# Hybrid transformer layer: block attention, mLSTM and gated feed-forward network

A Trainium2 kernel in Tile, and a series of changes to it. Each change is traced through the code, then its result is given.

The kernel first runs projections, block attention and an mLSTM over weight units that `split_unit` (for the first four, the opening loop) splits into high and low F32R halves, and each block of a product with a unit is three matmuls of such halves. The feed-forward part then walks `ITEMS`: `gc_run` and `gu_main` form Winograd-style gated products from seven "bq" tiles, and the "ds" items multiply the hidden operands in `hb` by the down weights. Its weights are mostly loaded into "R" tiles, split (except the gu items' W11, whose halves go to "A" tiles) into "W" tiles by `gc_prep`, `gu_prep` and `ds_prep`, and read by TensorE into the PSUM tags "mm", "S" and "acc". Activations sit in tags "A" (one S-wide plane) and "A4" (four planes). The framework makes the semaphores; slots of each tag go out in the code order of first writes, while `at` sets priorities from `plan`.

## The inputs

The reference program's inputs, by name, type and shape:

~~~text
x: float32 [1, 512, 1024]
norm_mix_g: float32 [1, 1024]
w_in: float32 [1, 1024, 5640]
conv_w: float32 [1, 4, 1024]
b_igate: float32 [1, 4]
b_fgate: float32 [1, 4]
mlstm_norm_g: float32 [1, 512]
w_proj_a: float32 [1, 512, 1024]
w_proj_b: float32 [1, 512, 1024]
w_out: float32 [1, 1024, 1024]
norm_ffn_g: float32 [1, 1024]
w_gate_up: float32 [1, 1024, 5632]
w_down: float32 [1, 2816, 1024]
norm_final_g: float32 [1024]
~~~

## The kernel

This version passes the check below. Parts that the changes do not touch are left out, as marked.

~~~python
from contextlib import ExitStack
import numpy as np
import concourse.bass as bass
import concourse.tile as tile
from concourse import mybir
from concourse._compat import with_exitstack
F32 = mybir.dt.float32
F32R = mybir.dt.float32r
BF16 = mybir.dt.bfloat16
AF = mybir.ActivationFunctionType
ALU = mybir.AluOpType
AX = mybir.AxisListType.X
P = 128
S = 512
D = 1024
KT = D // P
AH = 8
BH = 4
DFF = 2816
FT = DFF // P
EPS = 1e-6
NEG = -1e30
NEGM = -3e38
SETS = {AF.Exp: 6, AF.Ln: 6, AF.Silu: 18, AF.Sigmoid: 2}
QA, KA, VA, QKB, VB, OB, IB, FB, GA, GB = 0, 512, 1024, 1536, 2560, 3072, 3584, 3588, 3592, 4616
G1, G2, G3, CV, MG, GBIAS = 0, 8, 16, 24, 56, 60
NV = 61
NWARM = 9
C_ID, C_TRI, C_HM, C_MM = 0, 128, 256, 260
NC_ = C_MM + 128
RS = [slice(0, 512), slice(512, 896), slice(896, 1280), slice(1280, 1792)]
RW = 1792
KR = [(0, slice(0, 512)), (1, slice(0, 384)), (2, slice(0, 256)), (2, slice(256, 384))]
WO = (0, 4, 1, 5, 2, 6, 3, 7)
FEAT = np.array([256 * a + 32 * WO.index(m) + j for m in range(KT) for a in range(4) for j in range(32)])
def _unit_order():
    u = []
    u += [("q", 0), ("q", 1), ("k", 0), ("k", 1), ("q", 2), ("q", 3)]
    u += [("va", 0), ("va", 1), ("va", 2), ("va", 3), ("k", 2), ("k", 3)]
    u += [("ob", 0), ("ob", 1)]
    u += [("vb", i) for i in range(4)]
    for h in (0, 2):
        u += [("qkb", h), ("qkb", 4 + h), ("qkb", h + 1), ("qkb", 5 + h)]
    u += [("ob", 2), ("ob", 3)]
    u += [("ga", m) for m in range(8)]
    u += [("gb", m) for m in range(8)]
    u += [("p", m) for m in range(8)]
    u += [("wo", m) for m in WO]
    return u
UNITS = _unit_order()
NGEN = len(UNITS)
NG = 5
H_OFF, L_OFF, S_OFF, U_OFF, E_OFF, O_OFF, D_OFF, S4_OFF, R_OFF, RD_OFF = 1800, 800, 3800, 0, 3000, 1500, 1500, 10000, 1440, 1360
GH, GL, GS, GLD, BLD, HLD = 5000, 4000, 6500, 16000, 16000, 16000
PRE = 120
ITEMS = [("gc", 0)]
for _j in range(1, NG):
    ITEMS += [("gc", _j), ("ds", _j - 1)]
ITEMS += [("gu", _j) for _j in range(4 * NG, FT)] + [("ds", NG - 1)]
@with_exitstack
def hybrid_layer_kernel(ctx: ExitStack, tc, xT, wall, wgc, wgu, wds, wdl, g3v, vecs, wgates, consts, rope, out):
    nc = tc.nc
    V, A, T = nc.vector, nc.scalar, nc.tensor
    NA, NA4, NR, NW = 33, 9, 8, 10
    NX = 2
    cst = ctx.enter_context(tc.tile_pool(name="cst", bufs=1))
    act = ctx.enter_context(tc.tile_pool(name="act", bufs=NA))
    sm = ctx.enter_context(tc.tile_pool(name="sm", bufs=6))
    psum = ctx.enter_context(tc.tile_pool(name="ps", bufs=2, space=bass.MemoryType.PSUM))
    dram = ctx.enter_context(tc.tile_pool(name="dr", bufs=1, space=bass.MemoryType.DRAM))
    cnt = [0]
    def nm(p="t"):
        cnt[0] += 1
        return f"{p}{cnt[0]}"
    def slot(dt=F32, name="a"):
        return act.tile([P, S], dt, name=nm(name), tag="A")
    def slot4(dt=F32, name="f"):
        return act.tile([P, 4, S], dt, name=nm(name), tag="A4", bufs=NA4)
    def blk(dt=F32, name="b", raw=False):
        t = dict(tag="R", bufs=NR) if raw else dict(tag="W", bufs=NW)
        return act.tile([P, 2 * S], dt, name=nm(name), **t)
    def blk2(dt=F32, name="b", raw=False):
        return blk(dt, name, raw).rearrange("p (x c) -> p x c", x=2)
    def mmb():
        return psum.tile([P, S], F32, name=nm("mm"), tag="mm", bufs=3)
    def sb():
        return psum.tile([P, S], F32, name=nm("s"), tag="S", bufs=3)
    def accb():
        return psum.tile([P, S], F32, name=nm("acc"), tag="acc", bufs=2)
    def small(shape, name="sm", dt=F32):
        return sm.tile(shape, dt, name=nm(name), tag="sm%d" % shape[-1])
    f = lambda t: t.bitcast(F32)
    ph = {"set": None, "load": None, "ins": [], "manual": True}
    raw_ins = lambda i: getattr(i, "ins", i)
    def table(set_id):
        if ph["set"] == set_id:
            return
        with ExitStack() as es:
            for i in ph["ins"]:
                es.enter_context(tc.issue_after(i))
            ld = A.add_instruction(
                mybir.InstLoadActFuncSet(name=nc.get_next_instruction_name(), act_func_set_id=set_id)
            )
        ph.update(set=set_id, load=raw_ins(ld), ins=[])
    def act_(out_, in_, func, **kw):
        if func not in SETS:
            return A.activation(out_, in_, func, **kw)
        table(SETS[func])
        if ph["manual"]:
            return A.activation(out_, in_, func, **kw)
        with tc.issue_after(ph["load"]):
            i = A.activation(out_, in_, func, **kw)
        ph["ins"].append(raw_ins(i))
        return i
    def split_hl(src, name="h", dst=None):
        h, l = dst or (slot(F32R, name + "h"), slot(F32R, name + "l"))
        act_(h, src, AF.Copy)
        V.tensor_tensor(l, src, f(h), op=ALU.subtract)
        return h, l
    quads = {}
    def pair4(key, i):
        if i % 2 == 0:
            quads[key] = slot4(F32R, key)
        o = 2 * (i % 2)
        return quads[key][:, o, :], quads[key][:, o + 1, :]
    raw = {}
    whl = {}
    wstate = {"pair": 0, "split": 0}
    NU = len(UNITS)
    LOOK = 2
    def load_pair():
        p = wstate["pair"]
        if p * 2 >= NU:
            return
        for u in (2 * p, 2 * p + 1):
            raw[u] = blk(name="raw", raw=True)
            nc.sync.dma_start(raw[u], wall[u])
        wstate["pair"] += 1
    def split_unit():
        u = wstate["split"]
        wstate["split"] += 1
        whl[u] = split_hl(raw.pop(u), dst=(blk(F32R, "wh"), blk(F32R, "wl")))
        if u % 2 == 1:
            load_pair() if u < NGEN - 4 else st["load"](1)
    def mm3(ps, wh, wl, wk, rh, rl, start, stop):
        n = len(wk)
        for j, k in enumerate(wk):
            c = slice(k * P, (k + 1) * P)
            T.matmul(ps, wh[:, c], rh[j], start=start and j == 0, stop=False)
            T.matmul(ps, wl[:, c], rh[j], start=False, stop=False)
            T.matmul(ps, wh[:, c], rl[j], start=False, stop=stop and j == n - 1)
    man = ExitStack()
    man.enter_context(tc.manual_schedule())
    warm = cst.tile([P, 1], F32, name="warm")
# ... lines 155 to 157 left out
    zero = cst.tile([P, S], BF16, name="zero")
# ... lines 159 to 162 left out
    vec = cst.tile([P, NV], F32, name="vec")
    nc.scalar.dma_start(vec, vecs)
    t0 = [slot4(name="raw0") for _ in range(2)]
    xs = [slot(name="x") for _ in range(KT)]
    for k in range(KT):
        for j in (0, 2) if k == 0 else (0,):
            c = slice(j * P, (j + 2) * P if k == 0 else S)
            nc.sync.dma_start(t0[k // 4][:, k % 4, c], wall[k // 2, :, (k % 2) * S : (k % 2 + 1) * S][:, c])
            if j == 0:
                nc.sync.dma_start(xs[k], xT[k])
    wstate["pair"] = 2
    wstate["split"] = 4
    load_pair()
    con = cst.tile([P, NC_], F32, name="con")
    nc.sync.dma_start(con, consts)
    gw = slot(name="gw").rearrange("p (k c) -> p k c", c=64)
    nc.sync.dma_start(gw, wgates)
    cosr, sinr = slot(name="cos"), slot(name="sin")
    nc.sync.dma_start(cosr, rope[0])
    nc.sync.dma_start(sinr, rope[1])
    col = lambda i: vec[:, i : i + 1]
    ident = con[:, C_ID : C_ID + P]
    ones = cst.tile([P, P], F32, name="ones")
    V.memset(ones, 1.0)
    epsc = cst.tile([P, 1], F32, name="epsc")
    V.memset(epsc, EPS)
    onesr = cst.tile([P, P], F32R, name="onesr")
# ... lines 190 to 194 left out
    def add_sq(key, src, k):
        if k == 0:
            ssum[key] = slot(name="sq")
            act_(ssum[key], src, AF.Square)
            return
        s = slot(name="sq")
        act_(s, src, AF.Square)
        V.tensor_tensor(ssum[key], ssum[key], s, op=ALU.add)
    gws = []
    def split_gw():
        for j in range(2):
            t = slot(F32R, "gws").rearrange("p (k x c) -> p k x c", k=4, x=2)
            split_hl(gw[:, 4 * j : 4 * j + 4, :], dst=(t[:, :, 0, :], t[:, :, 1, :]))
            gws.extend(t[:, k] for k in range(4))
# ... lines 209 to 244 left out
    mask2 = cst.tile([P, 2 * P], F32, name="mask2")
# ... lines 246 to 248 left out
    def newton(r, v, new):
        t = new()
        V.tensor_tensor(t, r, r, op=ALU.mult)
        V.scalar_tensor_tensor(t, t, -0.5, v, op0=ALU.mult, op1=ALU.mult)
        V.scalar_tensor_tensor(t, t, 1.5, r, op0=ALU.add, op1=ALU.mult)
        return t
    def columns(row, dst, n=1):
        d = dram.tile([n, S], F32, name=nm("row"))
        nc.gpsimd.dma_start(d, row)
        for h in range(n):
            nc.gpsimd.dma_start(dst[:, :, h], d[h].rearrange("(j p) -> p j", p=P))
    def rstd_rows(ssq, ones, c=slice(0, S)):
        n = c.stop - c.start
        ps = sb()
        for j, q in enumerate(ssq):
            T.matmul(ps[:, :n], ones, q[:, c], start=j == 0, stop=j == len(ssq) - 1)
        v, r = slot(name="v")[:, :n], slot(name="r")[:, :n]
        act_(r, ps[:, :n], AF.Ln, scale=1.0 / D, bias=epsc)
        V.tensor_scalar(v, ps[:, :n], 1.0 / D, EPS, op0=ALU.mult, op1=ALU.add)
        act_(r, r, AF.Exp, scale=-0.5)
        return newton(r, v, lambda: slot(name="rn")[:, :n])
    bulk = []
    def advance(n=1):
        for _ in range(n):
            while bulk:
                try:
                    next(bulk[0])
                    break
                except StopIteration:
                    bulk.pop(0)
    def drain(g=None):
        while bulk and (g is None or g in bulk):
            advance()
    def add(g):
        bulk.append(g)
        return g
    def fill(n=1, mid=None):
        for _ in range(n):
            u = pos[0]
            if u >= len(UNITS):
                if mid:
                    mid()
                return
            while wstate["split"] <= min(u + LOOK, NGEN - 1):
                split_unit()
            pos[0] += 1
            kind, i = UNITS[u]
            g = run[kind](i, *whl.pop(u))
            next(g, None)
            if mid:
                mid()
            for _ in g:
                pass
    run = {}
    ctxd = {}
    def proj(wh, wl):
        ps = mmb()
        mm3(ps, wh, wl, range(8), uh, ul, True, True)
        return ps
    st = {}
    def run_qk(kind):
        def fn(i, wh, wl):
            ps = proj(wh, wl)
            yield
            z = slot(name="z")
            act_(z, ps, AF.Copy)
            zqk[(kind, i)] = z
        return fn
# ... lines 317 to 321 left out
    def rope_group(kind, g):
# ... lines 323 to 333 left out
        sd = dram.tile([4, P, S], F32, name=nm("sd"))
# ... lines 335 to 358 left out
    def gate_group(g):
# ... lines 360 to 367 left out
        vb = cst.tile([P, 2, 4], F32, name=nm("vb"))
# ... lines 369 to 375 left out
        def products(ps, t, units):
            c = slice(t * P, (t + 1) * P)
            for j, (wh, wl) in units:
                for e in range(2):
                    k = 2 * j + e
                    h, l = wh[:, S * e : S * e + S], wl[:, S * e : S * e + S]
                    T.matmul(ps, uh[k][:, c], h, start=k == 0, stop=False)
                    T.matmul(ps, uh[k][:, c], l, start=False, stop=False)
                    T.matmul(ps, ul[k][:, c], h, start=False, stop=k == KT - 1)
# ... lines 385 to 421 left out
    def flush():
        for _ in range(len(pend)):
            pend.pop(0)()
    conv = {}
    qkm = {}
    def run_qkb(i, wh, wl):
        ps = proj(wh, wl)
        yield
        z = slot(name="zc")
        V.tensor_tensor(z, ps, rb, op=ALU.mult)
        add(conv_taps(i, z))
    def conv_taps(i, z):
        a = slot(name="cv")
        w = lambda j: col(CV + 4 * i + j)
        V.tensor_scalar(a, z, w(3), None, op0=ALU.mult)
        for s_ in (1, 2, 3):
            V.scalar_tensor_tensor(
                a[:, s_:], z[:, : S - s_], w(3 - s_), a[:, s_:], op0=ALU.mult, op1=ALU.add
            )
        conv[i] = a
        yield
# ... lines 443 to 455 left out
    def run_g(kind):
        def fn(i, wh, wl):
            ps = proj(wh, wl)
            yield
            z = slot(name=kind)
            if kind == "ob" and i >= 2:
                act_(z, ps, AF.Copy)
            else:
                V.tensor_tensor(z, ps, rb, op=ALU.mult)
            gz[(kind, i)] = z
        return fn
# ... lines 467 to 485 left out
    h1d = dram.tile([4, P, D], F32, name="h1d")
    ng2 = cst.tile([P, KT], F32, name="ng2")
    def load_xr():
        m = WO[len(xr)]
        t = act.tile([P, S], F32, name=nm("xr"), tag="X", bufs=NX)
        nc.sync.dma_start(t, xT[m])
        xr.append(t)
    bq = {}
    ut = {}
    HS = S // 2
    def bop(o, k):
        if o < 6:
            t = bq[(o // 2, k // 2)].rearrange("p x c -> p (x c)")
            b = 1024 * (k % 2) + HS * (o % 2)
            return t[:, b : b + HS], t[:, b + 512 : b + 512 + HS]
        t = bq[(3, 0)][:, k, :]
        return t[:, 0:HS], t[:, HS:S]
    def bpair(q, k):
        if (q, k // 2) not in bq:
            bq[(q, k // 2)] = slot4(F32R, "bq")
        t = bq[(q, k // 2)]
        return t[:, 2 * (k % 2), :], t[:, 2 * (k % 2) + 1, :]
# ... lines 508 to 560 left out
    def wpair():
        return blk2(F32R, "w"), blk2(F32R, "w")
    def gu_load(i):
# ... lines 564 to 568 left out
        nc.gpsimd.dma_start(s13, wgu[i][:, 512:1536].rearrange("p (x c) -> p x c", x=2), accum_op=ALU.add)
        r = blk2(name="raw", raw=True)
        nc.sync.dma_start(r, wgu[i].rearrange("p (x c) -> p x c", x=4)[:, 1:4:2])
        sw["gu", 4 * NG + i] = {"w11": w11, "r": r, "s13": s13}
    def gc_load(c, w):
        g = sw.setdefault(("gc", c), {})
        x, add_ = {"W11": (2, None), "S1": (0, 1), "W12": (3, None), "S3": (0, 2), "W22": (1, None)}[w]
        g["raw", w] = [blk(name="raw", raw=True) for _ in range(2)]
        for j, t in enumerate(g["raw", w]):
            nc.sync.dma_start(t, wgc[c, x][:, j * D : j * D + D])
        for j, t in enumerate(g["raw", w]):
            if add_:
                nc.gpsimd.dma_start(t, wgc[c, add_][:, j * D : j * D + D], accum_op=ALU.add)
    clock = {"at": {}, "end": 0}
    def plan():
        t = 0
        LONG = {"W12": 4, "LAST": 1, "W22": 4, "S4": 5}
        seq = [(ITEMS[0], "W11")]
        for j, x in enumerate(ITEMS):
            if j == len(ITEMS) - 1:
                seq += [(x, w) for w in ("S1", "S2", "W12", "S3", "LAST", "W22", "S4")]
                continue
            y = ITEMS[j + 1]
            seq += [(x, w) for w in (("S2", "S1") if x[0] == "gu" else ("S1", "S2")) + ("W12", "S3")]
            if x[0] == "gu" or y[0] == "gu":
                seq += [(y, "W11"), (x, "S4"), (x, "W22")]
            else:
                seq += [(x, "S4"), (x, "W22"), (y, "W11")]
        for x, w in seq:
            clock["at"][x, w] = t
            if x == ITEMS[-1]:
                t += 1360 * LONG.get(w, 2)
            else:
                t += {"gc": 5440, "gu": 1440, "ds": 2720}[x[0]]
        clock["end"] = t
    def at(key, w, off=0):
        t = clock["at"][key, w] + off
        tc.cur_priority = clock["base"] + (t if t > 0 else t // PRE)
    def gu_prep(i):
        key = ("gu", i)
        g = sw[key]
        r, s13, w11 = g["r"], g["s13"], g["w11"]
        def hl(w, src, dst):
            at(key, w, -H_OFF)
            act_(dst[0], src, AF.Copy)
            at(key, w, -L_OFF)
            V.tensor_tensor(dst[1], src, f(dst[0]), op=ALU.subtract)
            return dst
        g["W11"] = hl("W11", w11, (slot(F32R, "w11h"), slot(F32R, "w11l")))
        h, l = hl("S1", s13, wpair())
        g["S1"], g["S3"] = (h[:, 0, :], l[:, 0, :]), (h[:, 1, :], l[:, 1, :])
        at(key, "S2", -S_OFF)
        V.tensor_tensor(s13[:, 0, :], s13[:, 0, :], w11, op=ALU.add)
        V.tensor_tensor(s13[:, 1, :], s13[:, 0, :], r[:, 1], op=ALU.add)
        h, l = hl("S2", s13, wpair())
        g["S2"], g["S4"] = (h[:, 0, :], l[:, 0, :]), (h[:, 1, :], l[:, 1, :])
        h, l = hl("W12", r, wpair())
        g["W22"], g["W12"] = (h[:, 0, :], l[:, 0, :]), (h[:, 1, :], l[:, 1, :])
    GC_W = ("W11", "S1", "S2", "W12", "S3", "S4", "W22")
    def gc_prep(c):
        key = ("gc", c)
        g = sw[key]
        raw_ = lambda w: g["raw", w]
        for w in GC_W:
            src = raw_({"S2": "S1", "S4": "S1"}.get(w, w))
            g[w] = []
            for j, t in enumerate(src):
                h, l = blk(F32R, "w"), blk(F32R, "w")
                at(key, w, 2720 * j - GH)
                act_(h, t, AF.Copy)
                at(key, w, 2720 * j - GL)
                V.tensor_tensor(l, t, f(h), op=ALU.subtract)
                g[w].append((h, l))
            for n, a in (("S1", "W11"), ("S2", "W12")):
                if w != ("S1" if n == "S1" else "W12"):
                    continue
                for j in range(2):
                    at(key, "S2" if n == "S1" else "S3", 2720 * j - GS)
                    V.tensor_tensor(raw_("S1")[j], raw_("S1")[j], raw_(a)[j], op=ALU.add)
    def gc_run(c):
        key = ("gc", c)
        g = sw.pop(key)
        two = range(2)
        def product(ps, w, o, first=False):
            for j, (wh, wl) in enumerate(g[w]):
                for t in two:
                    at(key, w, 2720 * j + 1360 * t)
                    q = slice(t, HS, 2)
                    for e in range(2):
                        k = 2 * j + e
                        bh, bl = (b[:, q] for b in bop(o, k))
                        d = slice(e * S, (e + 1) * S)
                        T.matmul(ps[t], bh, wh[:, d], start=first and k == 0, stop=False, skip_group_check=not first)
                        T.matmul(ps[t], bh, wl[:, d], start=False, stop=False, skip_group_check=not first)
                        T.matmul(ps[t], bl, wh[:, d], start=False, stop=k == 3, skip_group_check=not first)
        def done(w, t):
            at(key, w, 4080 + 1360 * t)
        def copies(ps, w, name):
            r = []
            for t in two:
                done(w, t)
                r.append(slot(name=name))
                act_(r[t], ps[t], AF.Copy)
            return r
        X = [mmb() for _ in two]
        product(X, "W11", 0, first=True)
        a = copies(X, "W11", "ga")
        Z = [sb() for _ in two]
        product(Z, "S1", 1, first=True)
        x3 = copies(Z, "S1", "gx")
        product(X, "S2", 4)
        b = copies(X, "S2", "gb")
        if c == 0:
            second_norm(key)
        rg = st["rg"]
        Y = [accb() for _ in two]
        product(Y, "W12", 2, first=True)
        for t in two:
            done("W12", t)
            V.tensor_tensor(a[t], Y[t], a[t], op=ALU.subtract)
        product(X, "S3", 5)
        for t in two:
            done("S3", t)
            V.tensor_tensor(x3[t], X[t], x3[t], op=ALU.add)
            act_(x3[t], x3[t], AF.Silu, scale=rg[:, t + 2 : t + 3])
        ht = slot4(name="ht").rearrange("p j (b h e x) -> p (j b) h e x", h=2, e=32, x=2)
        def turn(t, u, s):
            V.tensor_tensor(u, u, s, op=ALU.mult)
            V.transpose(ht[:, :, t // 2, :, t % 2], u.rearrange("p (b e) -> p b e", e=32))
        product(Z, "S4", 3)
        for t in two:
            done("S4", t)
            V.tensor_tensor(b[t], Z[t], b[t], op=ALU.add)
            at(key, "W22", 1360 * t)
            turn(t + 2, b[t], x3[t])
        product(X, "W22", 6)
        for t in two:
            done("W22", t)
            s = slot(name="gs")
            act_(s, X[t], AF.Silu, scale=rg[:, t : t + 1])
            turn(t, a[t], s)
        at(key, "W22", 5440 + 3000)
        fa = hid_t[c] = slot4(name="fa")
        for i in range(4):
            for j in range(4):
                (nc.gpsimd if i % 2 else nc.sync).dma_start(
                    fa[32 * j : 32 * j + 32, i, :], ht[32 * i : 32 * i + 32, 4 * j : 4 * j + 4].rearrange("p b h e x -> p (b h e x)")
                )
    hid_t = {}
    def gc_hid(c):
        fa = hid_t.pop(c).rearrange("p a (F e) -> p F a e", F=4)
        v = lambda t: t.rearrange("p (a e) -> p a e", a=4)
        qs = slot(name="hq")
        for i in range(2):
            at(("ds", c), "W11", 8000 * i - HLD)
            e, o = fa[:, 2 * i], fa[:, 2 * i + 1]
            (eA, eB), (oA, oB) = ((x[:, :, 0:64], x[:, :, 64:128]) for x in (e, o))
            q_ = qs[:, HS * i : HS * i + HS]
            t = slot(name="hs")
            lo, hi = v(t[:, A_]), v(t[:, B_])
            V.tensor_tensor(hi, oB, eB, op=ALU.subtract)
            V.tensor_tensor(eB, eA, eB, op=ALU.add)
            V.tensor_tensor(lo, eB, oB, op=ALU.subtract)
            V.tensor_tensor(v(q_), oA, lo, op=ALU.subtract)
            p0, p1 = ((slot(F32R, "ac"), slot(F32R, "ac")) for _ in range(2))
            for n, c_ in enumerate((A_, B_)):
                x, (h, l) = (eA, eB)[n], (v(y[:, c_]) for y in p0)
                act_(h, x, AF.Copy, scale=-1.0)
                V.scalar_tensor_tensor(l, x, -1.0, f(h), op0=ALU.mult, op1=ALU.subtract)
                split_hl((oA, oB)[n], dst=tuple(v(y[:, c_]) for y in p1))
            p2 = split_hl(t, "ac")
            q = slot(F32R, "ac")
            split_hl(q_, dst=(q[:, A_], q[:, B_]))
            ops = [(p[0][:, c_], p[1][:, c_]) for p in (p0, p1, p2) for c_ in (A_, B_)]
            hb[c].append(ops + [(q[:, A_], q[:, B_])])
    def second_norm(key):
        at(key, "S2")
        hl = split_hl(ssum[2], "sq")
        at(key, "W12", -1)
        rb2 = st["rb2"] = rstd_rows(hl, onesr)
        rc, nrc = st["rc"], st["nrc"] = [cst.tile([P, 4], F32, name=n_) for n_ in ("rc2", "nrc2")]
        columns(rb2[0:1, :], rc.rearrange("p (j h) -> p j h", h=1))
        V.tensor_scalar(nrc, rc, -1.0, None, op0=ALU.mult)
        rg = st["rg"] = cst.tile([P, 4], F32, name="rg2")
        d = dram.tile([1, S], F32, name=nm("row"))
        nc.gpsimd.dma_start(d, rb2[0:1, :])
        nc.gpsimd.dma_start(rg.rearrange("p (h x) -> p h x", x=2), d[0].rearrange("(h p x) -> p h x", h=2, x=2))
        residual()
    def ds_load(n):
        g = sw["ds", n] = {"w": {}}
        for j, k in enumerate(("W11", "W21", "W22", "W12")):
            g[k] = blk(name="raw", raw=True)
            nc.sync.dma_start(g[k], wds[n, j])
        if n == NG - 1:
            for k in range(LK):
                raw["dl", k] = blk(name="raw", raw=True)
                nc.sync.dma_start(raw["dl", k], wdl[k])
    DS_W = ("W11", "S1", "S2", "W12", "S3", "S4", "W22")
    def ds_prep(n):
        key = ("ds", n)
        g = sw[key]
        w = g["w"]
        for k in DS_W if n < NG - 1 else DS_W[:3] + (0, 1) + DS_W[3:5] + DS_W[:4:-1]:
            if k in (0, 1):
                dl_prep(k)
                continue
            if k[0] == "S":
                a, b = {"S1": ("W21", "W22"), "S2": ("S1", "W11"), "S3": ("W11", "W21"), "S4": ("S2", "W12")}[k]
                at(key, k, -S_OFF if k != "S4" or n < NG - 1 else -S4_OFF)
                g[k] = blk(name="sw")
                V.tensor_tensor(g[k], g[a], g[b], op=ALU.add)
# ... lines 780 to 784 left out
    def prod(ps, w, o, first=False):
        wh, wl = w
        for k in range(4):
            c = slice(k * P, (k + 1) * P)
            bh, bl = bop(o, k)
            T.matmul(ps, wh[:, c], bh, start=first and k == 0, stop=False, skip_group_check=not first)
            T.matmul(ps, wl[:, c], bh, start=False, stop=False, skip_group_check=not first)
            T.matmul(ps, wh[:, c], bl, start=False, stop=k == 3, skip_group_check=not first)
    A_, B_ = slice(0, HS), slice(HS, S)
    def gu_first(i):
        key = ("gu", i)
        g = sw[key]
        at(key, "W11")
        g["X"] = mmb()[:, 0:HS]
        prod(g["X"], g["W11"], 0, first=True)
        at(key, "W11", R_OFF)
        g["s"] = slot(name="s12")
        act_(g["s"][:, A_], g["X"], AF.Copy)
    def gu_main(i):
        key = ("gu", i)
        g = sw[key]
        x, s12 = g["X"], g["s"]
        at(key, "S2")
        prod(x, g["S2"], 4)
        at(key, "S2", R_OFF)
        act_(s12[:, B_], x, AF.Copy)
        at(key, "S1")
        z = g["Z"] = sb()[:, 0:HS]
        prod(z, g["S1"], 1, first=True)
        at(key, "S1", R_OFF)
        gt = g["t"] = slot(name="gt")
        act_(gt[:, B_], z, AF.Copy)
        at(key, "W12")
        y = accb()[:, 0:HS]
        prod(y, g["W12"], 2, first=True)
        at(key, "W22", U_OFF)
        u = g["u"] = slot(name="up")
        V.tensor_tensor(u[:, A_], y, s12[:, A_], op=ALU.subtract)
        at(key, "S3")
        prod(x, g["S3"], 5)
        at(key, "S3", R_OFF)
        V.tensor_tensor(gt[:, B_], x, gt[:, B_], op=ALU.add)
    hb = [[] for _ in range(NG)]
    hid = []
    def gu_last(i):
        key = ("gu", i)
        g = sw.pop(key)
        x, z, t, u, s12 = g["X"], g["Z"], g["t"], g["u"], g["s"]
        rb2 = st["rb2"]
# ... lines 834 to 851 left out
    def ds_prod(ps, w, n, o, t, first=False):
        wh, wl = w
        c = slice(t * P, (t + 1) * P)
        for k in range(2):
            bh, bl = (x[:, c] for x in hb[n][k][o])
            d = slice(k * S, (k + 1) * S)
            T.matmul(ps, bh, wh[:, d], start=first and k == 0, stop=False, skip_group_check=not first)
            T.matmul(ps, bh, wl[:, d], start=False, stop=False, skip_group_check=not first)
            T.matmul(ps, bl, wh[:, d], start=False, stop=k == 1, skip_group_check=not first)
    LK = FT - 4 * NG
    DL = []
    def dl_prep(k):
        at(ITEMS[-1], "W12", -H_OFF)
        DL.append(split_hl(raw.pop(("dl", k)), dst=(blk(F32R, "w"), blk(F32R, "w"))))
    def ds_run(n):
# ... lines 867 to 872 left out
        X = [mmb() for t in two]
# ... lines 874 to 880 left out
        Z = [sb() for t in two]
# ... lines 882 to 920 left out
    def ds_end():
# ... lines 922 to 928 left out
        U = 1360
        v_ = lambda: small([P, 1], "v1")
        def add_(t, j, ps, c, d=slice(0, S)):
            h = hs[t][j][:, d]
            return V.scalar_tensor_tensor(h, ps[:, d], c, h, op0=ALU.mult, op1=ALU.add)
        def square(t, j, d=slice(0, S)):
            s = v_()
            act_(slot(name="sq")[:, d], hs[t][j][:, d], AF.Square, scale=D**-0.5, accum_out=s)
            ss.setdefault(t, []).append(s)
        def rstd(t, w_, o):
            at(key, w_, o - 600)
            *s, e = ss[t]
            z, v, q = v_(), v_(), v_()
            i = V.tensor_scalar(z, s[0], s[-1] if len(s) > 1 else 0.0, EPS, op0=ALU.add, op1=ALU.add)
            at(key, w_, o)
            act_(q, e, AF.Ln, bias=z)
            V.tensor_tensor(v, e, z, op=ALU.add)
            return q, v, (i, act_(q, q, AF.Exp, scale=-0.5))
        def apply(t, q, j):
            V.scalar_tensor_tensor(hs[t][j], hs[t][j], q, g3[j], op0=ALU.mult, op1=ALU.mult)
            act_(hs[t][1 - j], hs[t][1 - j], AF.Copy, scale=q)
            for e in (j, 1 - j):
                (nc.scalar if t == 3 and e != j else nc.sync).dma_start(out[t][:, e * S : e * S + S], hs[t][e])
        def times_g(t, j):
            V.tensor_tensor(hs[t][j], hs[t][j], g3[j], op=ALU.mult)
        def last(ps, t, j, first=False, d=slice(0, S)):
            q, c = slice(t * P, (t + 1) * P), slice(j * S + d.start, j * S + d.stop)
            for k in range(LK):
                (ah, al), (wh, wl) = hid[k], DL[k]
                g = dict(skip_group_check=not first)
                T.matmul(ps[:, d], ah[:, q], wh[:, c], start=first and k == 0, stop=False, **g)
                T.matmul(ps[:, d], ah[:, q], wl[:, c], start=False, stop=False, **g)
                T.matmul(ps[:, d], al[:, q], wh[:, c], start=False, stop=k == LK - 1, **g)
        qs = []
        X, Z = [mmb() for t in two], [sb() for t in two]
        for t in two:
            at(key, "W11", U * t)
            ds_prod(X[t], w["W11"], n, 0, t, first=True)
            at(key, "S2", U * t)
            add_(t, 0, X[t], nr[t])
        for t in two:
            at(key, "S1", U * t)
            ds_prod(Z[t], w["S1"], n, 1, t, first=True)
        for t in two:
            at(key, "S2", U * t)
            ds_prod(X[t], w["S2"], n, 4, t)
            at(key, "W12", U * t)
            add_(t + 2, 0, X[t], nr[t + 2])
        for t in two:
            at(key, "W12", 2 * U * t)
            y = accb()
            last(y, t, 0, first=True)
            ds_prod(y, w["W12"], n, 2, t)
            at(key, "W12", 2 * U * (t + 1) + D_OFF)
            add_(t, 0, y, r[t])
            square(t, 0)
        for t in two:
            at(key, "S3", U * t)
            ds_prod(X[t], w["S3"], n, 5, t)
            at(key, "S3", U * t + D_OFF)
            add_(t + 2, 1, X[t], r[t + 2])
        for t in two:
            at(key, "W22", U * t - 1000)
            add_(t + 2, 1, Z[t], r[t + 2])
        at(key, "LAST")
        y = accb()
        last(y, 2, 1, first=True)
        at(key, "W22", 2000)
        add_(2, 1, y, nr[2])
        square(2, 1)
        for t in two:
            at(key, "W22", 2 * U * t)
            ds_prod(X[t], w["W22"], n, 6, t)
            last(X[t], t, 1)
            at(key, "W22", 2 * U * t + 1000)
            times_g(t, 0)
            at(key, "W22", 2 * U * (t + 1) + 200)
            add_(t, 1, X[t], r[t])
            square(t, 1)
            q, v, _ = rstd(t, "W22", 2 * U * (t + 1) + 2000)
            qs.append(newton(q, v, v_))
            if t == 0:
# ... lines 1011 to 1032 left out
        ds_prod(Z[1], w["S4"], n, 3, 1)
        last(Z[1], 3, 0)
        at(key, "S4", 9 * U // 2 + 200)
        add_(3, 0, Z[1], nr[3])
        square(3, 0)
        at(key, "S4", 9 * U // 2)
        last(y, 3, 1, first=True, d=hi)
        at(key, "S4", 5 * U + 200)
        i = add_(3, 1, y, nr[3], hi)
        square(3, 1, hi)
        with tc.issue_after(raw_ins(i)):
            apply(2, qs[2], 0)
        q, v, i = rstd(3, "S4", 5 * U + 800)
        with tc.issue_after(raw_ins(i[0])):
            times_g(3, 0)
        apply(3, newton(q, v, v_), 1)
    def end_load():
        g3 = [act.tile([P, S], F32, name=nm("g3"), tag="X", bufs=NX) for _ in range(2)]
        hs = [[slot(name="h1") for _ in range(2)] for _ in range(4)]
        for j in range(2):
            nc.sync.dma_start(g3[j], g3v[j * S : (j + 1) * S].partition_broadcast(P))
        for t in range(4):
            for j in range(2):
                nc.sync.dma_start(hs[t][j], h1d[t][:, j * S : (j + 1) * S])
        st["h"] = g3, hs
    def ffn():
        plan()
        prep = {"gc": gc_prep, "gu": gu_prep, "ds": ds_prep}
        steps = []
        for kind, n in ITEMS:
            steps += [(kind, n, w) for w in ("W11", "S1", "W12", "S3", "W22")] if kind == "gc" else [(kind, n, None)]
        def load(n, timed=False):
            for _ in range(n):
                kind, i, w = steps.pop(0)
                if timed:
                    at((kind, i), w or "W11", -(GLD if w else BLD))
                if w:
                    gc_load(i, w)
                else:
                    {"ds": ds_load, "gu": gu_load}[kind](i)
        def upto(t):
            while steps and ITEMS.index(steps[0][:2]) <= t:
                load(1, True)
        def prepare(t):
            if t < len(ITEMS):
                kind, n = ITEMS[t]
                if kind == "ds":
                    gc_hid(n)
                prep[kind](n)
        st["load"] = load
        while pos[0] < NGEN - 1:
            fill(1)
        c = tc.cur_priority
        clock["base"] = c + 60
        upto(1)
        prepare(0)
        tc.cur_priority = c
        fill(1)
        for t, (kind, n) in enumerate(ITEMS):
            upto(t + 2)
            prepare(t + 1)
            if kind == "gc":
                gc_run(n)
            elif t == len(ITEMS) - 1:
                ds_end()
            elif kind == "ds":
                ds_run(n)
                if ITEMS[t + 1][0] == "gu":
                    gu_first(ITEMS[t + 1][1])
            else:
                gu_main(n)
                if n == FT - 2:
                    end_load()
                if ITEMS[t + 1][0] == "gu":
                    gu_first(ITEMS[t + 1][1])
                gu_last(n)
    rb = rstd_rows([ssum[1]], ones)
    V.tensor_tensor(cosr, cosr, rb, op=ALU.mult)
    V.tensor_tensor(sinr, sinr, rb, op=ALU.mult)
    pg = sb()
    for k in range(KT):
        w = gws[k].rearrange("p x c -> p (x c)")
        T.matmul(pg, w, uh[k], start=k == 0, stop=False)
        T.matmul(pg, w, ul[k], start=False, stop=k == KT - 1)
    rt = cst.tile([P, 4], F32, name="rt")
    columns(rb[0:1, :], rt.rearrange("p (j h) -> p j h", h=1))
    man.close()
    ph["manual"] = False
    add(rope_group("q", 0))
    advance(2)
    gt = slot(name="gt")
    act_(gt[0:36, :], pg[64:100, :], AF.Copy)
    V.tensor_tensor(gt[0:36, :], pg[0:36, :], gt[0:36, :], op=ALU.add)
    V.tensor_tensor(gt[0:36, :], gt[0:36, :], rb[0:36, :], op=ALU.mult)
    V.tensor_scalar(gt[0:36, :], gt[0:36, :], vec[0:36, GBIAS : GBIAS + 1], None, op0=ALU.add)
    fill(1)
    advance(1)
    add(rope_group("k", 0))
    advance(2)
    fill(1)
    advance(2)
    fill(1)
    flush()
    scr = dram.tile([BH, RW], F32, name="scr")
    cS = cst.tile([P, 16], F32, name="cS")
    def gates():
        ir, fg = gt[0:4, :], gt[32:36, :]
        ab, lg = slot(name="ab")[32:36, :], slot(name="lg")[32:36, :]
        fr = slot(name="fr")[0:4, :]
        V.scalar_tensor_tensor(ab, fg, -1.0, fg, op0=ALU.mult, op1=ALU.max)
        act_(lg, ab, AF.Exp, scale=-1.0)
        act_(lg, lg, AF.Ln, bias=1.0)
        yield
        V.scalar_tensor_tensor(fr, fg, 0.0, lg, op0=ALU.min, op1=ALU.subtract)
        zr = slot(name="zr")[0:4, :]
        V.memset(zr, 0.0)
        mr = slot(name="mr")[0:4, :]
        V.tensor_tensor_scan(mr, fr, ir, 0.0, op0=ALU.add, op1=ALU.max)
        yield
        rr = [slot(name="rr")[0:4, 0 : c.stop - c.start] for c in RS]
        cr = slot(name="cr")[0:4, :]
        for j in range(4):
# ... lines 1155 to 1158 left out
            V.tensor_tensor(rr[KR[j][0]][:, KR[j][1]], b[:, o:], mr[:, o:], op=ALU.subtract)
            yield
        V.tensor_scalar(mr, mr, -2.0, 78.0, op0=ALU.mult, op1=ALU.min)
        act_(rr[3], mr, AF.Exp)
        for b in range(4):
            nc.gpsimd.dma_start(scr[:, RS[b]], rr[b])
        columns(cr, cS.rearrange("p (j h) -> p j h", h=4), BH)
    fill(1)
# ... lines 1167 to 1171 left out
    add(rope_group("q", 1))
    ya = [None] * 4
    acc = {}
    def moba_a(h, b):
        qs, k1, k2 = stacks[("qs", h)], stacks[("ks1", h)], stacks[("ks2", h)]
        sums = small([P, 2], "su")
        if b == 0:
            ps = sb()
            cols = (slice(0, P), slice(P, 3 * P))
            for t in range(2):
# ... lines 1182 to 1184 left out
                T.matmul(o, qs[:, t * P : (t + 1) * P], k2[:, 0:n], start=False, stop=True)
            nmx = small([P, 2], "nm")
            ms = act.tile([P, S], F32, name=nm("ms"), tag="X", bufs=NX)
            for t in range(2):
# ... lines 1189 to 1196 left out
            def second():
                r = small([P, 2], "rc")
                V.reciprocal(r, sums)
                for t in range(2):
                    act_(pr[:, cols[t]], pr[:, cols[t]], AF.Copy, scale=r[:, t : t + 1])
# ... lines 1202 to 1204 left out
        ms = act.tile([P, S], F32, name=nm("ms"), tag="X", bufs=NX)
        mx = small([P, 2, 2], "mx")
        for t in range(2):
# ... lines 1208 to 1211 left out
            T.matmul(ps[:, :n], qs[:, c], k2[:, :n], start=False, stop=True)
            V.tensor_reduce(mx[:, t, 0:1], ps[:, 0:256], axis=AX, op=ALU.max)
            V.tensor_tensor_reduce(
                ms[:, 256 * t : n - 256 + 256 * t], ps[:, 256:n], mask2[:, (1 - t) * P :], 1.0, NEGM,
# ... lines 1216 to 1230 left out
        def second():
            V.tensor_tensor(sums, s4[:, 0, :], s4[:, 1, :], op=ALU.add)
            r = small([P, 2], "rc")
            V.reciprocal(r, sums)
            for t in range(2):
                c = slice(0, (3 + t) * P)
                act_(prs[t][:, c], prs[t][:, c], AF.Copy, scale=r[:, t : t + 1])
# ... lines 1238 to 1280 left out
    def ml_load(h):
        t = slot4(name="R").rearrange("p b t -> p (b t)")[:, 0:RW]
        nc.gpsimd.dma_start(t, scr[h : h + 1, :].partition_broadcast(P))
        rbc[h] = [t[:, c] for c in RS]
# ... lines 1285 to 1340 left out
    def ml_d1(h):
        num, den = acc.pop(("n", h)), acc.pop(("d", h))
        sqn, d2, nsb = slot(name="sqn"), slot(name="d2"), slot(name="nsb")
        act_(sqn, num, AF.Square)
        act_(d2, den, AF.Square)
        V.tensor_copy(nsb, num)
        V.tensor_tensor(d2, d2, rbc[h][3], op=ALU.max)
        return split_hl(sqn, "sq"), d2, nsb
# ... lines 1349 to 1360 left out
    def ml_e(h, t):
        ob = gz.pop(("ob", h))
        if h >= 2:
            V.tensor_tensor(ob, ob, rb, op=ALU.mult)
        act_(ob, ob, AF.Sigmoid)
        V.scalar_tensor_tensor(t, t, col(MG + h), ob, op0=ALU.mult, op1=ALU.mult)
        yb[h] = split_hl(t, dst=pair4("yb", h))
# ... lines 1368 to 1375 left out
    def norm_d2(h, a1):
        norms_out[h] = ml_d2(h, *a1)
        yield
    LA, LC = 3, 1
# ... lines 1380 to 1397 left out
        def mid():
            if n == 5:
                gate_group(1)
            for g in todo.pop(n, ()):
                add(g)
            advance(2 if n < 13 else 3)
            second()
# ... lines 1405 to 1435 left out
def _tiles(w):
    K, M = w.shape
    return np.ascontiguousarray(
        w.reshape(K // P, P, M // P, P).transpose(2, 1, 0, 3).reshape(M // P, P, (K // P) * P)
    )
def _ktiles(w):
    return np.ascontiguousarray(w.reshape(4, 2, P, 512).transpose(0, 2, 1, 3).reshape(4, P, 1024))
def _pack(inp):
# ... lines 1444 to 1496 left out
    rope = np.stack([np.tile(np.cos(ang), (4, 1)), np.tile(np.sin(ang), (4, 1))]).astype(np.float32)
    return {"xT": xT, "wall": wall, "wgc": wgc, "wgu": wgu, "wds": wds, "wdl": wdl, "g3v": np.ascontiguousarray(inp["norm_final_g"]), "vecs": vec, "wgates": wg, "consts": con, "rope": rope}
_INS = ["xT", "wall", "wgc", "wgu", "wds", "wdl", "g3v", "vecs", "wgates", "consts", "rope"]
def kernel(**inputs):
# ... lines 1501 to 1505 left out
    for name in _INS:
        a = np.ascontiguousarray(packed[name])
        arrays[f"in_{name}_dram"] = a
        args.append(nc.dram_tensor(f"in_{name}_dram", a.shape, mybir.dt.from_np(a.dtype), kind="ExternalInput").ap())
    args.append(nc.dram_tensor("out_0_dram", (4, P, D), F32, kind="ExternalOutput").ap())
# ... lines 1511 to 1516 left out
~~~

## The check

Each version is built for the chip and then run in the instruction-level simulator with its race detector on. The run must end, and the outputs must be finite and agree with the reference within bounds. A version can fail by a data race (a PSUM bank conflict among them), a semaphore race, a deadlock, NaN or inf, wrong values, a read of memory that it has not written, or a refusal by the build. The simulator fills memory that was never written with NaN and refuses most reads of bytes that still belong to an earlier tile. Tile gives a tile its slot at its first write; tiles of one tag take their slots in the order in which the code first writes them, while other ready work may be reordered; a deadlock over slots is found when the kernel is built.

## Change 1, to the kernel above

~~~diff
--- before.py
+++ after.py
@@ -61,7 +61,7 @@
 def hybrid_layer_kernel(ctx: ExitStack, tc, xT, wall, wgc, wgu, wds, wdl, g3v, vecs, wgates, consts, rope, out):
     nc = tc.nc
     V, A, T = nc.vector, nc.scalar, nc.tensor
-    NA, NA4, NR, NW = 33, 9, 8, 10
+    NA, NA4, NR, NW = 33, 8, 10, 10
     NX = 2
     cst = ctx.enter_context(tc.tile_pool(name="cst", bufs=1))
     act = ctx.enter_context(tc.tile_pool(name="act", bufs=NA))
~~~

The change lowers the slot count of tag "A4" from nine to eight and raises that of tag "R" from eight to ten. Two things are to be checked: whether the ten "R" slots fit in SBUF beside the other pools, and whether eight "A4" slots hold every slot4() tile live at once, including the bq tiles with ht and fa in gc_run.

A `slot4` tile is [P, 4, S] in F32, 4 × 512 × 4 = 8,192 bytes per partition. A `blk` tile is 1,024 × 4 = 4,096 bytes. One "A4" slot fewer gives back 8,192 bytes and two more "R" slots take 8,192, so the pool keeps the size it had and fits.

For "A4", `bop` reads `bq[(o // 2, k // 2)]` for o below 6 and k below 4, which is six tiles, and `bq[(3, 0)]` for o = 6. These seven serve every `gc_run` and the gu items. `gc_run(0)` writes `ht`, which takes the eighth slot. Then `fa = hid_t[c] = slot4(name="fa")` is first written by the 16 copies that read `ht`.

`fa` therefore waits for a slot. `ht` can go only after those copies have read it, and the copies wait for `fa`. No bq tile can go either: `gc_run(2)` still reads them, and before it in the code stands `ds_run(0)`, whose `hb[0]` operands `gc_hid` makes from `fa`. Nine tiles are needed against eight slots, and the build deadlocks.

Verdict: it deadlocks.

Result: the version deadlocked.

~~~text
DeadlockException: Deadlock detected!
Tile fa865_4185 (needed by I-4190, InstDMACopy from kernel.py::714) is waiting for a slot of tag 'A4' of pool 'act' (bufs=8); all of that tag's slots are held by bq710_3441, bq720_3487, bq722_3493, bq723_3497, bq745_3637, bq755_3686, bq757_3692, ht862_4122.
Tile w836_3933 (needed by I-3935, InstActivation from kernel.py::107) is waiting for a slot of tag 'W' of pool 'act' (bufs=10); all of that tag's slots are held by w822_3903, w823_3904, w824_3907, w825_3908, w830_3921, w831_3922, w832_3925, w833_3926, w834_3929, w835_3930.
[cut]
~~~

## Change 2, to the kernel above

~~~diff
--- before.py
+++ after.py
@@ -51,7 +51,8 @@
 NGEN = len(UNITS)
 NG = 5
 H_OFF, L_OFF, S_OFF, U_OFF, E_OFF, O_OFF, D_OFF, S4_OFF, R_OFF, RD_OFF = 1800, 800, 3800, 0, 3000, 1500, 1500, 10000, 1440, 1360
-GH, GL, GS, GLD, BLD, HLD = 5000, 4000, 6500, 16000, 16000, 16000
+GH, GL, GS, BLD, HLD = 5000, 4000, 6500, 16000, 16000
+GLD = {"S1": ("W11", 22000), "S3": ("W11", 21000), "W11": ("W11", 14000), "W12": ("W12", 14000), "W22": ("W22", 16000)}
 PRE = 120
 ITEMS = [("gc", 0)]
 for _j in range(1, NG):
@@ -708,15 +709,17 @@
             act_(s, X[t], AF.Silu, scale=rg[:, t : t + 1])
             turn(t, a[t], s)
         at(key, "W22", 5440 + 3000)
-        fa = hid_t[c] = slot4(name="fa")
+        d = hid_t[c] = dram.tile([P, 4, S], F32, name=nm("ad"))
         for i in range(4):
-            for j in range(4):
-                (nc.gpsimd if i % 2 else nc.sync).dma_start(
-                    fa[32 * j : 32 * j + 32, i, :], ht[32 * i : 32 * i + 32, 4 * j : 4 * j + 4].rearrange("p b h e x -> p (b h e x)")
-                )
+            nc.sync.dma_start(
+                d[:, i].rearrange("(g o) x -> o g x", o=32), ht[32 * i : 32 * i + 32].rearrange("p (g b) h e x -> p g (b h e x)", g=4)
+            )
     hid_t = {}
     def gc_hid(c):
-        fa = hid_t.pop(c).rearrange("p a (F e) -> p F a e", F=4)
+        fa = slot4(name="fa")
+        at(("ds", c), "W11", -HLD - 6000)
+        nc.sync.dma_start(fa, hid_t.pop(c))
+        fa = fa.rearrange("p a (F e) -> p F a e", F=4)
         v = lambda t: t.rearrange("p (a e) -> p a e", a=4)
         qs = slot(name="hq")
         for i in range(2):
@@ -1065,7 +1068,7 @@
             for _ in range(n):
                 kind, i, w = steps.pop(0)
                 if timed:
-                    at((kind, i), w or "W11", -(GLD if w else BLD))
+                    at((kind, i), GLD[w][0] if w else "W11", -(GLD[w][1] if w else BLD))
                 if w:
                     gc_load(i, w)
                 else:
~~~

The change routes ht to fa through a DRAM tile d, moves fa's allocation and load into gc_hid, and gives each gc_load weight its own priority. Two things are to be checked: whether the rearranged writes into d put each ht block where gc_hid reads it in fa, and whether the "R" tiles can still take their slots in code order under the GLD priorities.

`ht` is viewed as [P, 16, 2, 32, 2], 16 blocks of 128 values. For each i the target `d[:, i].rearrange("(g o) x -> o g x", o=32)` names d[32g + o, i, x], and the source names ht[32i + o, 4g : 4g + 4] as 512 values. So d[32g : 32g + 32, i] receives what the copies with j = g put into `fa`. The source keeps partitions in dim 0, from which alone the Trainium skill (DMA: Bandwidth & Descriptors) says they are taken. `nc.sync.dma_start(fa, hid_t.pop(c))` copies index for index, after the tracked writes of `d`. Seven bq tiles with `ht` and `fa` fill nine "A4" slots. The first writes run ht(0), fa(0), ht(1), fa(1) and so on, so a later `ht` needs at most the copies into `d` that read the last one, and a later `fa` the reads of the last `gc_hid`; neither needs a further "A4" slot.

`steps` still pops W11, S1, W12, S3, W22 per gc item, two tiles each, and `GLD` sets only priorities. The first four weights fill eight "R" slots. `gc_prep` splits W11 and S1, then adds W11 into S1, which is W11's last read, so W22 gets those two slots before it is split last. "W" tiles are written in `GC_W` order, the order in which `gc_run` multiplies. Every load waits only for earlier items or earlier weights.

Verdict: it passes the check.

Result: the version passed the check.

## Change 3, to the kernel above

~~~diff
--- before.py
+++ after.py
@@ -51,7 +51,8 @@
 NGEN = len(UNITS)
 NG = 5
 H_OFF, L_OFF, S_OFF, U_OFF, E_OFF, O_OFF, D_OFF, S4_OFF, R_OFF, RD_OFF = 1800, 800, 3800, 0, 3000, 1500, 1500, 10000, 1440, 1360
-GH, GL, GS, GLD, BLD, HLD = 5000, 4000, 6500, 16000, 16000, 16000
+GH, GL, GS, BLD, HLD = 5000, 4000, 6500, 16000, 16000
+GLD = {"S1": ("W11", 22000), "S3": ("W11", 21000), "W11": ("W11", 14000), "W12": ("W12", 14000), "W22": ("W22", 16000)}
 PRE = 120
 ITEMS = [("gc", 0)]
 for _j in range(1, NG):
@@ -77,7 +78,7 @@
     def slot4(dt=F32, name="f"):
         return act.tile([P, 4, S], dt, name=nm(name), tag="A4", bufs=NA4)
     def blk(dt=F32, name="b", raw=False):
-        t = dict(tag="R", bufs=NR) if raw else dict(tag="W", bufs=NW)
+        t = dict(tag="W", bufs=NR + NW)
         return act.tile([P, 2 * S], dt, name=nm(name), **t)
     def blk2(dt=F32, name="b", raw=False):
         return blk(dt, name, raw).rearrange("p (x c) -> p x c", x=2)
@@ -1065,7 +1066,7 @@
             for _ in range(n):
                 kind, i, w = steps.pop(0)
                 if timed:
-                    at((kind, i), w or "W11", -(GLD if w else BLD))
+                    at((kind, i), GLD[w][0] if w else "W11", -(GLD[w][1] if w else BLD))
                 if w:
                     gc_load(i, w)
                 else:
~~~

The change puts the raw and split weight tiles of blk under one tag "W" with NR + NW slots, and gives each gc_load weight its own priority through GLD. Two things are to be checked: whether raw tiles loaded ahead by upto leave slots for the h and l tiles whose writes free them, and whether the GLD priorities agree with the code order of first writes.

`ffn` issues loads before `prepare(0)`. Each `gc_load` makes two raw tiles, and `steps` lists five weights per gc item. Splitting units 57 and 59 calls `st["load"](1)`, which takes W11 and S1 of gc 0. `upto(1)` then pops the other three weights of gc 0 and all five of gc 1. That makes 10 × 2 = 20 raw tiles whose first writes stand before the first `h` of `gc_prep(0)`, all under a tag with NR + NW = 18 slots.

The ten tiles of gc 0 and the eight of gc 1's W11, S1, W12 and S3 hold 18 of 18. The first W22 tile of gc 1 is the nineteenth and waits. A raw tile goes only after `act_(h, t, AF.Copy)` and the subtraction have read it, and that `h` stands behind both W22 tiles in the same tag. W22 waits for a raw tile, the raw tile for `h`, and `h` for W22.

`GLD` changes only `tc.cur_priority`. Slots follow the code order of first writes, so no priority lets `h` pass W22. The build deadlocks.

Verdict: it deadlocks.

Result: the version deadlocked.

~~~text
DeadlockException: Deadlock detected!
Tile raw776_3770 (needed by I-3772, InstDMACopy from kernel.py::579) is waiting for a slot of tag 'W' of pool 'act' (bufs=18); all of that tag's slots are held by raw733_3548, raw734_3549, raw749_3647, raw750_3648, raw762_3736, raw763_3737, raw764_3740, raw765_3741, raw766_3746, raw767_3747, raw768_3750, raw769_3751, raw770_3754, raw771_3755, raw772_3760, raw773_3761, raw774_3764, raw775_3765.
If the tiles on a line above must be live at the same time, raise bufs= for their tag or give some of them another tag.
  line 1512, in kernel: with tile.TileContext(nc) as tc:
~~~
